# A change to a kernel

A Trainium2 kernel in raw Bass. Each change is traced through the code before it is run; then its result is given, and at the end why.

## The inputs

From the reference program:

~~~python
D_MODEL = 1024
BATCH = 1
SEQ = 256
DEPTH = 2
GRID_W = 64
CTX_LEN = 256
HEAD_DIM = 64
N_Q_HEADS = 8
N_KV_HEADS = 2
Q_PER_KV = N_Q_HEADS // N_KV_HEADS
ATTN_WIDTH = N_Q_HEADS * HEAD_DIM
KV_WIDTH = N_KV_HEADS * HEAD_DIM
N_FOURIER_GROUPS = 8
FOURIER_GROUP_DIM = 64
FOURIER_WIDTH = N_FOURIER_GROUPS * FOURIER_GROUP_DIM
MIX_WIDTH = ATTN_WIDTH + FOURIER_WIDTH
IN_WIDTH = ATTN_WIDTH + 2 * KV_WIDTH + FOURIER_WIDTH
WINDOW = 128
BLOCK = 128
FFN_HIDDEN = -(-8 * D_MODEL // (3 * 256)) * 256
ROPE_THETA = 10000.0
ROPE_PAIRS_PER_AXIS = HEAD_DIM // 4
RMS_EPS = 1e-6
N_MOD = 6
NEG_INF = -1e30
CHUNK = 64
D_RWKV = D_MODEL // 2
RWKV_HEAD = 64
RWKV_HEADS = D_RWKV // RWKV_HEAD
LORA_W = 64
LORA_A = 64
LORA_V = 32
LORA_G = 160
RWKV_GN_EPS = 64e-5
D_MLSTM = D_MODEL // 2
MLSTM_HEADS = 4
MLSTM_HEAD = D_MLSTM // MLSTM_HEADS
CONV_W = 4
MLSTM_NORM_EPS = 1e-5
D_FF = ((8 * D_MODEL // 3 + 255) // 256) * 256
NORM_EPS = 1e-6
HALF = 0.5
N_GATE = 2 * D_MODEL
def setup_inputs(seed=0):
    out = dict(first_inputs(seed))
    for name, value in second_inputs(seed + 1).items():
        if name != "x":
            out[name + "_2"] = value
    return out
def setup_inputs(seed=0):
    import zlib
    import numpy as np
    out = dict(_drawn_inputs(seed))
    spreads = {}
    factors = {'sink': 8.0,
     'rw_w_up_2': 4.106,
     'rw_a0_2': 3.311,
     'rw_k_k_2': 4.796,
     'rw_k_a_2': 2.863,
     'rw_gn_w_2': 3.502,
     'rw_gn_b_2': 7.171,
     'vres_bias_2': 62.32,
     'ml_conv_b_2': 8.0,
     'ml_i_bias_2': 64.0,
     'ml_norm_w_2': 3.248,
     'vres_down_2': 8.0,
     'vres_up_2': 8.0,
     'ffn2_norm_2': 3.263}
    for name, (base, spread) in spreads.items():
        noise = np.random.default_rng([zlib.crc32(name.encode()), seed]).standard_normal(out[name].shape)
        drawn = base * np.exp(spread * noise) if base else spread * noise
        out[name] = __import__('jax').numpy.asarray(drawn.astype(out[name].dtype))
    for name, factor in factors.items():
        out[name] = (out[name] * factor).astype(out[name].dtype)
    return out
~~~

## The kernel

This version passes the check below. Parts that the changes do not touch are left out, as marked.

~~~python
from contextlib import ExitStack
import numpy as np
import concourse.bass as bass
from concourse import mybir
F32 = mybir.dt.float32
F32R = mybir.dt.float32r
ALU = mybir.AluOpType
ACT = mybir.ActivationFunctionType
AX_X = mybir.AxisListType.X
P = 128
D = 1024
T = 256
KD = D // P
LAYERS = 2
FFN = 2816
FT = FFN // P
NMOD = 6 * KD
HD = 64
QT = 4
# ... lines 20 to 22 left out
RMS_EPS, GN_EPS, ML_EPS = 1e-6, 64e-5, 1e-5
R0, K0, V0, XWA, XG, MISC, MQ, MK, MO, GA, GB, MV = 0, 4, 8, 12, 13, 14, 15, 19, 23, 27, 35, 43
ZT = MV
# ... lines 26 to 32 stand in the diff
A_B1.append(A_B1[0] + B1_LAYER)
PROJ2, BR2, OUT2 = 24, 4, 4
B2_LAYER = FT + PROJ2 + BR2 + OUT2 + FT
# ... lines 36 to 41 stand in the diff
        out[name] = (at, at + w)
        at += w
    return out, at
# ... lines 45 to 52 left out
V, V_N = spans([("c", 2 * KD), ("b_ada", LAYERS * NMOD)]
               + [(f"{n}{l}", KD) for n in ("pre_mix", "post_mix", "pre_ffn", "post_ffn", "ffn1", "mix", "ffn2",
                                            "conv_b", "tap0", "tap1", "tap2", "tap3") for l in range(LAYERS)]
               + [("final", KD)]
               + [(f"mu{l}", MIXED) for l in range(LAYERS)]
               + [(f"{n}{l}", QT) for n in ("w0", "a0", "k_k", "k_a", "r_k", "gn_w", "gn_b", "ml_w")
                  for l in range(LAYERS)]
               + [("vbias1", QT)] + [(f"{n}{l}", 1) for n in ("ib", "fb") for l in range(LAYERS)]
               + [("sink", LAYERS * 8)])
SM, SM_N = spans([("waup", 512), ("gup", 512), ("mup", 512)])
def constants():
# ... lines 64 to 77 left out
    norm = 1.0 / np.sqrt(T * HD)
    two = np.kron(np.eye(2), np.ones((HD, HD)))
    chc, chs = (np.kron(np.eye(2), f(ch) * norm) for f in (np.cos, np.sin))
# ... lines 81 to 104 left out
    c2 = dict(ident=np.eye(P), ones=np.ones((P, P)), headones=two, headsum=headsum.reshape(P, -1),
# ... lines 106 to 119 left out
def program(nc, wa, wd, c1_in, c2_in, vec_in, small_in, four_in, x_in, ctx_in, out):
    with ExitStack() as ctx:
        def sb(name, *shape, dtype=F32):
            return ctx.enter_context(nc.sbuf_tensor(name, [P, *shape], dtype))
        def sem(name):
            return ctx.enter_context(nc.semaphore(name))
# ... lines 126 to 129 left out
        nsq = sb("nsq", KD, T)
# ... lines 131 to 134 left out
        c2 = sb("c2", C2_N)
        vec = sb("vec", V_N)
# ... lines 137 to 142 left out
        with nc.sbuf_tensor("work", [P, WORK], F32) as work:
# ... lines 144 to 149 left out
        ps = ctx.enter_context(nc.psum_tensor("ps", [P, 8, 512], F32))
# ... lines 151 to 181 left out
        xc = place(KD, T)
# ... lines 183 to 186 left out
        mix = work[:, shared:shared + KD * 2 * T].rearrange("p (a b) -> p a b", b=2 * T)
        c1 = place(C1_N)
        wfour = place(LAYERS * QT, P)
# ... lines 190 to 195 left out
        diff = work[:, slot0:slot0 + 15 * T].rearrange("p (a b) -> p a b", b=T)
# ... lines 197 to 208 left out
        am = work[:, slot0:slot0 + 2 * 384].rearrange("p (a b) -> p a b", b=384)
        ee = work[:, slot0 + 768:slot0 + 2 * 768].rearrange("p (a b) -> p a b", b=384)
        pm = work[:, slot0 + 1536:slot0 + 3 * 768].rearrange("p (a b) -> p a b", b=384)
        dn = work[:, slot0 + 2304:slot0 + 2304 + 512].rearrange("p (a b) -> p a b", b=T)
        ems = work[:, slot0 + 2816:slot0 + 2816 + 512].rearrange("p (a b) -> p a b", b=T)
        hN = work[:, slot0 + 3328:slot0 + 3328 + 1024].rearrange("p (a b) -> p a b", b=T)
        hc = work[:, slot0 + 4352:slot0 + 4352 + 1024].rearrange("p (a b) -> p a b", b=T)
        rows4 = z[:, MQ:MQ + 2 * QT, 1:T + 1]
        ya, yb = gg, bhc
        inv_norm = rows4[0:8, 0, :]
        umix = nsq
# ... lines 220 to 227 stand in the diff
            sem(n) for n in ("norm_sq", "norm_sum", "norm_rt", "norm_rstd", "norm_scaled", "norm_out"))
        proj_ready, proj_free = sem("proj_ready"), sem("proj_free")
        hi_a, hi_d, v_ready, hh_ready, hl_ready = (
            sem(n) for n in ("hi_a", "hi_d", "v_ready", "hh_ready", "hl_ready"))
        gu_done, dn_done, sg_ready, hid_mul, hid_rounded, hid_ready, ffn_out = (
            sem(n) for n in ("gu_done", "dn_done", "sg_ready", "hid_mul", "hid_rounded", "hid_ready", "ffn_out"))
        resid = sem("resid")
        rope_rot, rope_sin, rope_cos, rope_out = (sem(n) for n in ("rope_rot", "rope_sin", "rope_cos", "rope_out"))
        fo_dft, fo_fu, fo_ch, fo_fm, fo_w, fo_out = (
            sem(n) for n in ("fo_dft", "fo_fu", "fo_ch", "fo_fm", "fo_w", "fo_out"))
        at_sc, at_s, at_mx, at_nm, at_exp, at_den, at_rd, at_pn, at_tr, at_pt, at_pv, at_o = (
            sem(f"at_{n}") for n in ("sc", "s", "mx", "nm", "exp", "den", "rd", "pn", "tr", "pt", "pv", "o"))
        z_zero, kab = sem("z_zero"), sem("kab")
        rw_v, rw_a, rw_p, vres_v, vres_a, vres_p, lev_v, lev_a, lev_p, lev_g, ch_v, ch_a, ch_p = (
            sem(n) for n in ("rw_v", "rw_a", "rw_p", "vres_v", "vres_a", "vres_p", "lev_v", "lev_a", "lev_p", "lev_g",
                             "ch_v", "ch_a", "ch_p"))
        ml_v, ml_a, ml_p = (sem(n) for n in ("ml_v", "ml_a", "ml_p"))
        mh_arg, mh_s, mh_em, mh_nd, mh_am, mh_pm, mh_ee, mh_ems, mh_dn, mh_abs, mh_rc, mh_h = (
            sem(f"mh_{n}") for n in ("arg", "s", "em", "nd", "am", "pm", "ee", "ems", "dn", "abs", "rc", "h"))
        br_ready, br_part, br_free = (sem(n) for n in ("br_ready", "br_part", "br_free"))
        RV = Steps(["diff", "mix", "lw", "scan", "kk", "kq", "rnmax", "rn", "kkn", "b", "ka", "kp", "rkr", "bon", "l0",
# ... lines 249 to 258 left out
        MVS = Steps(["c0", "c1", "c2", "c3", "mn", "lf", "F", "g", "M", "nm", "fm", "hc", "rec", "hs", "yb"])
# ... lines 260 to 263 left out
        for l in range(LAYERS):
            order += [("pre_mix", l, 0), ("pre_mix", l, 1)]
            order += [("post_mix", l, 0), ("pre_ffn", l, 0), ("post_ffn", l, 0)]
            if l == 0:
                order += [("post_mix", l, 1), ("pre_ffn", l, 1), ("post_ffn", l, 1)]
        for l in range(LAYERS):
            order += [("ffn1", l, 0), ("mix", l, 0), ("ffn2", l, 0)]
        order.append(("final", 0, 0))
        n_two = {}
        for i, key in enumerate(order):
            n_id[key] = i
            if key[0] in ("pre_mix", "post_mix", "post_ffn"):
                n_two[key] = len(n_two)
# ... lines 277 to 287 stand in the diff
        for l in range(LAYERS):
            base = A_B2[l] + FT
            stages += [(f"ffn{3 + 2 * l}", A_B2[l], FT, 3 + 2 * l),
# ... lines 291 to 293 left out
        chunk0, n = {}, 0
        for name, _, count, _ in stages:
            chunk0[name] = n
            n += count
        tile0, first0, n, m = {}, {}, 0, 0
        for name, count in ([(f"{s}1{l}", t) for l in range(LAYERS) for s, t in (("proj", 10), ("out", KD))]
                            + [(f"proj2{l}", ZT + QT) for l in range(LAYERS)]):
# ... lines 301 to 309 stand in the diff
            elif value > 0:
                eng.wait_ge(semaphore, value)
        def shift_of(l, part, which):
            return lambda k: mod[:, l * NMOD + part * KD + k, which:which + 1]
        def gain_of(l, i, which):
            return lambda k: gain[:, l, i, k, which:which + 1]
        def token_cols(l, which):
            return slice(which * T, which * T + T)
# ... lines 318 to 325 stand in the diff
                sp.dma_start(ring_a[:, slot].rearrange("p a b c -> p (a b c)"), src).then_inc(a_loaded[slot], 16)
            def load_d(d, slot, src, wait=True):
                if wait:
                    sp.wait_ge(d_used, d - 1)
                sp.dma_start(ring_d[:, slot].rearrange("p a b -> p (a b)"), src).then_inc(d_loaded[slot], 16)
            for name, first, count, call in stages:
                c0 = chunk0[name]
                if call is None:
                    i = 0
# ... lines 335 to 340 stand in the diff
                        with sp.Fori(0, pairs) as n:
                            for u in range(2):
                                load_a(n * 2 + (c0 + i + u), (c0 + i + u) % 2,
# ... lines 344 to 353 left out
                with sp.Fori(0, (FT - 4) // 2) as n:
# ... lines 355 to 362 left out
            sp.wait_ge(norm_out, n_id[("final", 0, 0)] + 1)
            sp.dma_start(out, hn[:, :, :]).then_inc(out_stored, 16)
            sp.wait_ge(out_stored, 16)
        @block.gpsimd
        def _(pool):
            pool.wait_ge(norm_out, n_id[("post_ffn", 1, 0)] + 1)
            pool.wait_ge(fo_out, 3 * QT)
            nc.gpsimd.memset(z[:, :, 0:1], 0.0).then_inc(z_zero, 1)
            for l in range(LAYERS):
                if l:
                    pool.wait_ge(rw_p, RP.at("lg", l - 1))
                pool.dma_start(small, small_in[l]).then_inc(small_loaded, 16)
                for i, m in enumerate(LEVELS):
# ... lines 376 to 379 left out
                        pool.wait_ge(rw_v, RV.at("art", l))
                    nc.gpsimd.tensor_tensor(
                        units(aoff), units(at_), const(f"lev{m}")[:, None, :].to_broadcast([P, UNITS, CHUNK]),
# ... lines 383 to 398 stand in the diff
                if n:
                    act.wait_ge(norm_rstd, n)
                nc.scalar.activation(nrt[:, :], ps[:, 6, 0:T], ACT.Sqrt, bias=const("eps_rms"),
                                     scale=1.0 / D).then_inc(norm_rt, 1)
            def round_a(call, f, i=None):
                c, t = chunk0[f"ffn{call}"] + f, call * FT + f
                n = 16 * (c // 2 + 1)
                act.wait_ge(a_loaded[c % 2], n if i is None else i * 16 + n)
                wait(act, gu_done, t - 1, i)
                for part in range(2):
                    nc.scalar.copy(w_hi[:, f % 2, part], ring_a[:, c % 2, part]).then_inc(hi_a, 1)
            def round_d(call, f, i=None):
                d = call * FT + f
                n = 16 * (d // 2 + 1)
                act.wait_ge(d_loaded[d % 2], n if i is None else i * 16 + n)
                wait(act, dn_done, d - 1, i)
                nc.scalar.copy(d_hi[:, f % 2], ring_d[:, d % 2]).then_inc(hi_d, 1)
            def ffn(call, modulated=None):
                for k in range(KD):
                    act.wait_ge(v_ready, call * KD + k + 1)
                    if modulated is None:
                        nc.scalar.copy(h_hi[:, k, :], hn[:, k, :]).then_inc(hh_ready, 1)
                    else:
                        gains, shift = modulated
                        nc.scalar.activation(nsq[:, k, :], hn[:, k, :], ACT.Identity, scale=gains(k), bias=shift(k))
                        nc.scalar.activation(h_hi[:, k, :], hn[:, k, :], ACT.Identity, scale=gains(k), bias=shift(k))\
# ... lines 425 to 438 left out
                with act.Fori(0, FT // 2 - 2) as i:
# ... lines 440 to 443 left out
            def tile_ready(stage, i):
                if i % 2 or i == ZT + QT - 1:
                    act.wait_ge(a_used, chunk0[stage] + i // 2 + 1)
                else:
                    act.wait_ge(proj_ready, first0[stage] + i // 2 + 1)
            def empty(stage, i, dst, cols=slice(0, T)):
                tile_ready(stage, i)
                src = ps[:, 4 + (tile0[stage] + i) % 2, cols]
                if len(dst.shape) == 3:
                    src = src.rearrange("p (a b) -> p a b", b=P)
                nc.scalar.copy(dst, src).then_inc(proj_free, 1)
            def fourier(call, l, which):
                for j in range(QT):
                    act.wait_ge(fo_dft, call * QT + j + 1)
                    nc.scalar.copy(fu[:, j, :], ps[:, j, :]).then_inc(fo_fu, 1)
                for j in range(QT):
                    act.wait_ge(fo_ch, call * QT + j + 1)
                    nc.scalar.copy(fm[:, j, :], ps[:, j, 0:T]).then_inc(fo_fm, 1)
                for j in range(QT):
                    act.wait_ge(fo_w, call * QT + j + 1)
                    nc.scalar.copy(mixin[:, QT + j, token_cols(l, which)], ps[:, j, T:2 * T]).then_inc(fo_out, 1)
            def attention(call, l, which):
# ... lines 466 to 475 left out
                def turned(u):
# ... lines 477 to 480 left out
                    nc.scalar.copy(pt[:, u % 2, 0:n_keys // P, :],
                                   ps[:, 2 + u % 2, 0:n_keys].rearrange("p (a b) -> p a b", b=P)).then_inc(at_pt, 1)
                def out_pair(w):
                    blk, j = w // 4, w % 4
                    act.wait_ge(at_pv, call * 16 + 2 * w + 2)
                    nc.scalar.copy(mixin[:, j, which * T + blk * P:which * T + (blk + 1) * P],
                                   ps[:, 6 + w % 2, 0:P]).then_inc(at_o, 1)
                for u in range(16 + 4):
                    if u < 16:
                        exps(u)
                    if 1 <= u <= 16:
# ... lines 492 to 507 stand in the diff
                    act.wait_ge(norm_out, n_id[("post_ffn", 0, 0)] + 1)
                norm(("pre_mix", l, 0), x[:, :, :])
                if l:
                    act.wait_ge(norm_out, n_id[("post_ffn", 0, 1)] + 1)
                norm(("pre_mix", l, 1), xc)
# ... lines 513 to 515 left out
                nc.scalar.copy(raw[:, 0, 0:T], ps[:, bank, 0:T])
                nc.scalar.copy(kall[:, T:2 * T], ps[:, bank, T:2 * T]).then_inc(proj_free, 1)
                for j in range(QT):
                    empty(stage, 1 + j, raw[:, 1 + j, 0:n_q], slice(0, n_q))
                empty(stage, 1 + QT, v_tok, slice(0, 2 * T))
                for j in range(QT):
                    empty(stage, 2 + QT + j, u_tok[:, 0:n_blk, j * P:(j + 1) * P], slice(0, n_blk * P))
# ... lines 523 to 527 left out
                for j in range(KD):
                    empty(f"out1{l}", j, mix[:, j, 0:n_q], slice(0, n_q))
                for which in ([0, 1] if l == 0 else [0]):
                    act.wait_ge(proj_free, tile0[f"out1{l}"] + KD)
                    norm(("post_mix", l, which), mix[:, :, token_cols(l, which)])
                    act.wait_ge(norm_out, n_id[("post_mix", l, which)] + 1)
                    call = 2 * l + which
# ... lines 535 to 553 stand in the diff
                    act.wait_ge(z_zero, 1)
                else:
                    act.wait_ge(br_free, KD * l)
                def tiles(first, count):
                    with act.Fori(0, count // 2) as i:
# ... lines 559 to 568 left out
                act.wait_ge(rw_v, RV.at("mix", l))
# ... lines 570 to 584 left out
                nc.scalar.copy(gg, ps[:, 6:8, :].rearrange("p a (b t) -> p (a b) t", t=T)).then_inc(rw_a, 1)
# ... lines 586 to 602 left out
                def to_tokens(dst, banks):
                    src = ps[:, banks:banks + 2, :].rearrange("p b (u c) -> p (b u) c", c=P)
# ... lines 605 to 611 left out
                nc.scalar.activation(nsq[:, :, :], nsq[:, :, :], ACT.Silu).then_inc(ml_a, 1)
# ... lines 613 to 641 left out
                nc.scalar.activation(hN, hc, ACT.Square).then_inc(ml_a, 1)
# ... lines 643 to 647 left out
                for i in range(len(LEVELS)):
                    step = l * len(LEVELS) + i
                    for half in range(2):
                        act.wait_ge(lev_p, LP.at(f"w{half}", step))
                        nc.scalar.copy(units(ws)[:, half * 8:half * 8 + 8, :],
                                       ps[:, half, :].rearrange("p (u t) -> p u t", t=CHUNK)).then_inc(lev_a, 1)
                for c in range(NC_):
                    step = l * NC_ + c
                    act.wait_ge(ch_p, CP.at("r", step))
                    nc.scalar.copy(rr[:, :, c * CHUNK:(c + 1) * CHUNK],
# ... lines 658 to 660 left out
                                     scale=1.0 / HD).then_inc(rw_a, 1)
                act.wait_ge(rw_p, RP.at("yT", l))
                src = ps[0:64, 4:8, :].rearrange("p b (u c) -> p (b u) c", c=P)
# ... lines 664 to 705 stand in the diff
                nc.vector.reciprocal(rstd[:, :], nrt[:, :]).then_inc(norm_rstd, 1)
                dve.wait_ge(norm_rstd, n + 1)
                for k in range(KD):
                    ins = nc.vector.scalar_tensor_tensor(dst[:, k, :], src[:, k, :], gains(k), rstd[:, :],
                                                         ALU.mult, ALU.mult)
                if shift is None and onto is None:
                    ins.then_inc(norm_out, 1)
                    return
                ins.then_inc(norm_scaled, 1)
                dve.wait_ge(norm_scaled, n_two[key] + 1)
                if shift is not None:
                    to, add = shift
                    for k in range(KD):
                        ins = nc.vector.tensor_scalar(to[:, k, :], dst[:, k, :], add(k), None, ALU.add)
                    ins.then_inc(norm_out, 1)
                else:
                    nc.vector.tensor_tensor(onto, onto, dst[:, :, :], ALU.add).then_inc(norm_out, 1)
            def rest_a(call, f, i=None):
                c, t = chunk0[f"ffn{call}"] + f, call * FT + f
                for part in range(2):
                    n = 2 * t + part + 1
                    dve.wait_ge(hi_a, n if i is None else i * 4 + n)
                    ins = nc.vector.tensor_tensor(w_lo[:, f % 2, part], ring_a[:, c % 2, part],
                                                  w_hi[:, f % 2, part].bitcast(F32), ALU.subtract)
# ... lines 730 to 735 left out
            def norm_split(key, src, call, gains=None):
                n = n_id[key]
# ... lines 738 to 741 left out
                for k in range(KD):
                    if gains is None:
                        ins = nc.vector.tensor_tensor(hn[:, k, :], src[:, k, :], rstd[:, :], ALU.mult)
                    else:
                        ins = nc.vector.scalar_tensor_tensor(hn[:, k, :], src[:, k, :], gains(k), rstd[:, :],
                                                             ALU.mult, ALU.mult)
                    ins.then_inc(v_ready, 1)
                whole = nsq if gains is None else hn
                for k in range(KD):
                    dve.wait_ge(hh_ready, call * KD + k + 1)
                    if gains is not None:
# ... lines 753 to 755 left out
            def ffn(call):
# ... lines 757 to 775 left out
                with dve.Fori(0, FT // 2 - 2) as i:
# ... lines 777 to 780 left out
            def attention(call, l, which):
                n_keys = 2 * T if which == 0 else T
                def scores(u):
# ... lines 784 to 787 left out
                    if which == 0:
                        ins = nc.vector.scalar_tensor_tensor(
                            s_sb[:, r, :], ps[:, r, :], HD ** -0.5, const1("win")[:, blk * 2 * T:(blk + 1) * 2 * T],
                            ALU.mult, ALU.add)
# ... lines 792 to 799 left out
                def normalise(u):
                    g, r = call * 16 + u, u % 2
                    dve.wait_ge(at_exp, g + 1)
                    nc.vector.tensor_tensor(tiny[:, r, 4:5], tiny[:, r, 2:3], tiny[:, r, 3:4], ALU.add)\
                        .then_inc(at_den, 1)
                    dve.wait_ge(at_den, g + 1)
                    nc.vector.reciprocal(tiny[:, r, 5:6], tiny[:, r, 4:5]).then_inc(at_rd, 1)
                    dve.wait_ge(at_rd, g + 1)
                    if g >= 2:
# ... lines 809 to 827 stand in the diff
                nc.vector.tensor_tensor(rtmp, rot, sin, ALU.mult).then_inc(rope_sin, 1)
                nc.vector.tensor_tensor(raw[:, :, 0:T], raw[:, :, 0:T], cos, ALU.mult).then_inc(rope_cos, 1)
                dve.wait_ge(rope_sin, l + 1)
                dve.wait_ge(rope_cos, l + 1)
                nc.vector.tensor_tensor(kall[:, 0:T], raw[:, 0, 0:T], rtmp[:, 0, :], ALU.add)
                nc.vector.tensor_tensor(qr, raw[:, 1:5, 0:T], rtmp[:, 1:5, :], ALU.add).then_inc(rope_out, 1)
# ... lines 834 to 842 stand in the diff
                    norm(("post_mix", l, which), mixed, gain_of(l, 1, which), hn, onto=res)
# ... lines 844 to 854 stand in the diff
            for l in range(LAYERS):
# ... lines 856 to 864 stand in the diff
                dve.wait_ge(proj_free, p0 + MIXED)
                nc.vector.tensor_tensor(diff, z[:, 0:MIXED, 0:T], z[:, 0:MIXED, 1:T + 1], ALU.subtract)\
                    .then_inc(rw_v, 1)
                v("diff", l)
                for k in range(MIXED):
                    rows = slice(0, P) if k != MISC else slice(0, 32)
                    zz = z[rows, k, 1:T + 1]
                    ins = nc.vector.scalar_tensor_tensor(zz, diff[rows, k, :], vcol(f"mu{l}", k)[rows], zz,
                                                         ALU.mult, ALU.add)
                ins.then_inc(rw_v, 1)
                dve.wait_ge(proj_free, p0 + MK + QT)
                for tap in range(4):
                    if tap:
                        dve.wait_ge(ml_v, MVS.at(f"c{tap - 1}", l))
                    for k in range(2 * QT):
                        zz = z[:, MQ + k, 1:T + 1 - tap]
                        if tap == 0:
                            ins = nc.vector.tensor_scalar(nsq[:, k, :], zz, vcol(f"tap3{l}", k),
                                                          vcol(f"conv_b{l}", k), ALU.mult, ALU.add)
                        else:
                            ins = nc.vector.scalar_tensor_tensor(nsq[:, k, tap:T], zz, vcol(f"tap{3 - tap}{l}", k),
                                                                 nsq[:, k, tap:T], ALU.mult, ALU.add)
# ... lines 887 to 890 left out
                for j in range(QT):
                    ins = nc.vector.tensor_tensor_scan(lcum[:, j, :], const("restart"), lw[:, j, :], 0.0,
                                                       ALU.mult, ALU.add)
                ins.then_inc(rw_v, 1)
                v("mix", l)
# ... lines 896 to 902 left out
                else:
# ... lines 904 to 908 left out
                    nc.vector.tensor_tensor(zv, zv, e1, ALU.add).then_inc(vres_v, 1)
# ... lines 910 to 959 left out
                nc.vector.tensor_tensor_scan(row(5), ones_row, row(4), 0.0, ALU.mult, ALU.add).then_inc(ml_v, 1)
                m("F")
                nc.vector.scalar_tensor_tensor(row(6), ps[0:4, 6, 0:T], vcol(f"ib{l}", 0)[0:4], row(5),
                                               ALU.add, ALU.subtract).then_inc(ml_v, 1)
# ... lines 964 to 967 left out
                nc.vector.tensor_tensor(row(1), row(5), row(7), ALU.add).then_inc(ml_v, 1)
# ... lines 969 to 997 left out
                nc.vector.scalar_tensor_tensor(hc, wide(0), -1.0 / P, hN, ALU.mult, ALU.add).then_inc(ml_v, 1)
# ... lines 999 to 1041 left out
                for c in range(NC_):
# ... lines 1043 to 1057 left out
                    if c:
                        dve.wait_ge(ch_v, CV.at("nu", step))
                        nc.vector.tensor_tensor(state[:, (c + 1) % 2], sp_, sdec, ALU.add).then_inc(ch_v, 1)
# ... lines 1061 to 1070 left out
                nc.vector.tensor_tensor(units(yy), yps, wide_stat(1), ALU.add).then_inc(rw_v, 1)
# ... lines 1072 to 1080 left out
                for j in range(QT):
                    ins = nc.vector.tensor_scalar(tmp[:, j, :], tmp[:, j, :], vcol(f"gn_w{l}", j),
                                                  vcol(f"gn_b{l}", j), ALU.mult, ALU.add)
                ins.then_inc(rw_v, 1)
                v("gn", l)
                nc.vector.tensor_tensor(tmp, tmp, bon, ALU.add).then_inc(rw_v, 1)
# ... lines 1087 to 1089 left out
                for n in range(KD):
                    r = l * KD + n
                    if n % 2:
                        dve.wait_ge(a_used, chunk0[f"br{l}"] + n // 2 + 1)
                    else:
                        dve.wait_ge(br_ready, r // 2 + 1)
                    nc.vector.tensor_tensor(umix[:, n, :], ps[:, 4 + n % 2, 0:T], z[:, GA + n, 1:T + 1], ALU.mult)\
                        .then_inc(br_part, 1)
                    nc.vector.tensor_tensor(xs[:, n % 2, :], ps[:, 4 + n % 2, T:2 * T], z[:, GB + n, 1:T + 1], ALU.mult)\
                        .then_inc(br_part, 1)
                    dve.wait_ge(br_part, 2 * r + 2)
                    nc.vector.tensor_tensor(umix[:, n, :], umix[:, n, :], xs[:, n % 2, :], ALU.add).then_inc(br_free, 1)
# ... lines 1102 to 1126 stand in the diff
                for k in range(KD):
# ... lines 1128 to 1154 stand in the diff
                hi, lo, to_hi, to_lo = parts
                nc.tensor.matmul(out, hi, to_hi, start=start, stop=False, skip_group_check=True)
                nc.tensor.matmul(out, hi, to_lo, start=False, stop=False, skip_group_check=True)
                return nc.tensor.matmul(out, lo, to_hi, start=False, stop=stop, skip_group_check=True)
            def ffn(call, key):
                c0, d0 = chunk0[f"ffn{call}"], call * FT
                def gate_up(f, i=None):
# ... lines 1162 to 1165 left out
                    for part in range(2):
                        for k in range(KD):
                            if f == 0 and part == 0:
                                if k < KD - 1:
                                    pe.wait_ge(hl_ready, call * (KD - 1) + k + 1)
                                else:
                                    pe.wait_ge(norm_out, n_id[key] + 1)
                            mm = split_product(ps[:, 4 + f % 2, part * T:part * T + T],
                                               (w_hi[:, f % 2, part, k, :], w_lo[:, f % 2, part, k, :],
# ... lines 1175 to 1189 left out
                with pe.Fori(0, (FT - 2) // 2) as i:
# ... lines 1191 to 1196 left out
            def project(stage, i, h, cols):
                p, slot = tile0[stage] + i, (chunk0[stage] + i // 2) % 2
                if i % 2 == 0:
                    chunk_here(chunk0[stage] + i // 2, slot)
# ... lines 1201 to 1206 left out
            def project_tokens(stage, i, h, blocks):
                p, slot = tile0[stage] + i, (chunk0[stage] + i // 2) % 2
# ... lines 1209 to 1240 left out
            def attention(call, l, which):
# ... lines 1242 to 1245 left out
                def scores(u):
                    g, blk, j, kv = call * 16 + u, u // 8, u // 2 % 4, u % 2
                    half = slice(kv * HD, kv * HD + HD)
# ... lines 1249 to 1262 left out
                def values(u):
                    g, w, kv = call * 16 + u, u // 2, u % 2
                    half = slice(kv * HD, kv * HD + HD)
# ... lines 1266 to 1273 left out
                for u in range(18):
                    if u < 16:
                        scores(u)
                    if 1 <= u <= 16:
# ... lines 1278 to 1288 stand in the diff
                norm(("pre_mix", l, 1))
                pe.wait_ge(norm_out, n_id[("pre_mix", l, 1)] + 1)
                stage, n_q = f"proj1{l}", (2 * T, T)[l]
                for i in range(10):
                    if i == 0:
                        project(stage, i, h2, slice(0, 2 * T))
                    elif i <= QT:
                        project(stage, i, h2, slice(0, n_q))
                    else:
# ... lines 1298 to 1303 stand in the diff
                        mm.then_inc(rope_rot, 1)
                for which in ([0, 1] if l == 0 else [0]):
# ... lines 1306 to 1314 stand in the diff
                for which in ([0, 1] if l == 0 else [0]):
                    norm(("post_mix", l, which))
                    norm(("pre_ffn", l, which))
                    ffn(2 * l + which, ("pre_ffn", l, which))
                    norm(("post_ffn", l, which))
            heads = [(slice(0, 64), 0), (slice(64, 128), 1)]
            for l in range(LAYERS):
                norm(("ffn1", l, 0))
                ffn(3 + 2 * l, ("ffn1", l, 0))
                norm(("mix", l, 0))
                pe.wait_ge(norm_out, n_id[("mix", l, 0)] + 1)
                p0, c0 = tile0[f"proj2{l}"], chunk0[f"proj2{l}"]
                def tiles(first, count):
                    with pe.Fori(0, count // 4) as i:
# ... lines 1329 to 1341 left out
                pe.wait_ge(small_loaded, 16 * (l + 1))
                half = lambda j: slice(j % 2 * T, j % 2 * T + T)
                cols = lambda j: slice(j * P, j * P + P)
# ... lines 1345 to 1557 left out
def lay_out(a):
# ... lines 1559 to 1570 left out
    for l in range(LAYERS):
        w = a["w_in_2"][l]
        at = 0
        part = {}
# ... lines 1575 to 1594 left out
    vec = {"c": np.stack([a["c"][0].reshape(KD, P), a["c_ctx"].reshape(KD, P)], 1).reshape(-1, P).T,
# ... lines 1596 to 1599 left out
        for name, src in (("pre_mix", "norm_pre_mix"), ("post_mix", "norm_post_mix"), ("pre_ffn", "norm_pre_ffn"),
                          ("post_ffn", "norm_post_ffn"), ("ffn1", "ffn1_norm_2"), ("mix", "mix_norm_2"),
                          ("ffn2", "ffn2_norm_2"), ("conv_b", "ml_conv_b_2"), ("w0", "rw_w0_2"), ("a0", "rw_a0_2"),
                          ("k_k", "rw_k_k_2"), ("k_a", "rw_k_a_2"), ("r_k", "rw_r_k_2"), ("gn_w", "rw_gn_w_2"),
                          ("gn_b", "rw_gn_b_2"), ("ml_w", "ml_norm_w_2")):
# ... lines 1605 to 1608 left out
        for name, src in (("ib", "ml_i_bias_2"), ("fb", "ml_f_bias_2")):
            vec[f"{name}{l}"] = np.concatenate([a[src][l], zeros(P - 4)])[:, None]
    vec = np.concatenate([vec[n] for n in V], 1)
# ... lines 1612 to 1616 left out
    c1, c2 = constants()
# ... lines 1618 to 1631 left out
~~~

## The check

Each version is built for the chip and then run in the instruction-level simulator with its race detector on. The run must end, and the outputs must be finite and agree with the reference within bounds. A version can fail by a data race, a semaphore race, a deadlock, NaN or inf, wrong values, a read of memory that it has not written, or a refusal by the build. The simulator fills memory that was never written with NaN and refuses most reads of bytes that still belong to an earlier tile.

## Change 1, to the kernel above

~~~diff
--- before.py
+++ after.py
@@ -26,7 +26,8 @@
 MIXED = MISC + 1
 XG2, IROW, FROW, VROW = 0, 32, 64, 96
 A_ADA = 0
-ADA = NMOD // 2
+ADA_FIRST = KD
+ADA_REST = NMOD // 2 - KD
 A_B1 = [LAYERS * NMOD // 2]
 PROJ1, OUT1 = 5, 4
 B1_LAYER = PROJ1 + OUT1 + FT
@@ -36,6 +37,7 @@
 A_B2 = [A_B1[1] + B1_LAYER, A_B1[1] + B1_LAYER + B2_LAYER]
 N_A = A_B2[1] + B2_LAYER
 WORK = 33200
+PIECES = 4
 def spans(widths):
     at, out = 0, {}
     for name, w in widths:
@@ -220,8 +222,8 @@
         a_loaded = [sem("a_loaded0"), sem("a_loaded1")]
         d_loaded = [sem("d_loaded0"), sem("d_loaded1")]
         a_used, d_used = sem("a_used"), sem("d_used")
-        in_loaded, const_loaded, small_loaded, out_stored = (
-            sem(n) for n in ("in_loaded", "const_loaded", "small_loaded", "out_stored"))
+        in_loaded, vec_loaded, c2_loaded, const_loaded, small_loaded, out_stored = (
+            sem(n) for n in ("in_loaded", "vec_loaded", "c2_loaded", "const_loaded", "small_loaded", "out_stored"))
         cs_ready, ada_row, ada_turned, ada_free, gain_ready = (
             sem(n) for n in ("cs_ready", "ada_row", "ada_turned", "ada_free", "gain_ready"))
         norm_sq, norm_sum, norm_rt, norm_rstd, norm_scaled, norm_out = (
@@ -277,11 +279,12 @@
         ffns = [(0, 0), (0, 1), (1, 0)] + [(2, 0), (3, 0), (4, 0), (5, 0)]
         a_dram_ffn = [A_B1[0] + PROJ1 + OUT1, A_B1[1] + PROJ1 + OUT1,
                       A_B2[0], A_B2[0] + FT + PROJ2 + BR2 + OUT2, A_B2[1], A_B2[1] + FT + PROJ2 + BR2 + OUT2]
-        stages = [("ada0", A_ADA, ADA, None)]
+        ada_parts = [ADA_FIRST, ADA_REST + ADA_FIRST, ADA_REST]
+        ada_from = [sum(ada_parts[:i]) for i in range(4)]
+        stages = [("ada0", A_ADA, ada_parts[0], None)]
         for l in range(LAYERS):
             stages.append((f"proj1{l}", A_B1[l], PROJ1, None))
-            if l == 0:
-                stages.append(("ada1", A_ADA + ADA, ADA, None))
+            stages.append((f"ada{l + 1}", A_ADA + ada_from[l + 1], ada_parts[l + 1], None))
             stages.append((f"out1{l}", A_B1[l] + PROJ1, OUT1, None))
             for call in ([0, 1] if l == 0 else [2]):
                 stages.append((f"ffn{call}", a_dram_ffn[ffns[call][0]], FT, call))
@@ -301,9 +304,12 @@
             tile0[name], first0[name] = n, m
             n += count
             m += count // 2
-        ADA_STEPS = range(2, 2 + ADA // 2)
-        def ada_chunk(which, u):
-            return which * (ADA // 2) + u - 2
+        def ada_step(l, which, u):
+            steps = ada_parts[l + 1] // (LAYERS - l)
+            return ada_from[l + 1] + which * steps + u - 2 if 2 <= u < 2 + steps else None
+        def ada_chunk(g):
+            part = max(i for i in range(3) if ada_from[i] <= g)
+            return chunk0[f"ada{part}"] + g - ada_from[part]
         def wait(eng, semaphore, value, i=None):
             if i is not None:
                 eng.wait_ge(semaphore, i * 2 + value)
@@ -318,8 +324,6 @@
         block = ctx.enter_context(nc.Block())
         @block.sync
         def _(sp):
-            sp.dma_start(x[:, :, :], x_in).then_inc(in_loaded, 16)
-            sp.dma_start(xc, ctx_in).then_inc(in_loaded, 16)
             def load_a(c, slot, src, wait=True):
                 if wait:
                     sp.wait_ge(a_used, c - 1)
@@ -335,6 +339,8 @@
                     if c0 == 0:
                         load_a(0, 0, wa[first], wait=False)
                         load_a(1, 1, wa[first + 1], wait=False)
+                        sp.dma_start(x[:, :, :], x_in).then_inc(in_loaded, 16)
+                        sp.dma_start(xc, ctx_in).then_inc(in_loaded, 16)
                         i = 2
                     pairs = (count - i) // 2
                     if pairs:
@@ -383,16 +389,22 @@
                         ALU.mult).then_inc(lev_g, 1)
         @block.scalar
         def _(act):
-            act.dma_start(c2[:, :], c2_in).then_inc(const_loaded, 16)
-            act.dma_start(vec[:, :], vec_in).then_inc(const_loaded, 16)
+            act.dma_start(vec[:, :], vec_in).then_inc(vec_loaded, 16)
+            act.dma_start(c2[:, :], c2_in).then_inc(c2_loaded, 16)
             act.dma_start(c1, c1_in).then_inc(const_loaded, 16)
             act.dma_start(wfour.rearrange("p a b -> p (a b)"), four_in).then_inc(const_loaded, 16)
-            act.wait_ge(const_loaded, 64)
+            act.wait_ge(vec_loaded, 16)
             nc.scalar.activation(cs[:, :, :].rearrange("p k w -> p (k w)"),
                                  vec[:, V["c"][0]:V["c"][1]], ACT.Silu).then_inc(cs_ready, 1)
-            def norm(key, src, call=None):
+            def norm(key, src, call=None, ready=None, also=None):
                 n = n_id[key]
-                nc.scalar.activation(nsq[:, :, :], src, ACT.Square).then_inc(norm_sq, 1)
+                for i in range(PIECES):
+                    k = slice(i * KD // PIECES, (i + 1) * KD // PIECES)
+                    if ready is not None:
+                        act.wait_ge(resid, PIECES * ready + i + 1)
+                    nc.scalar.activation(nsq[:, k, :], src[:, k, :], ACT.Square).then_inc(norm_sq, 1)
+                if also is not None:
+                    also()
                 if call is not None:
                     round_a(call, 0)
                 act.wait_ge(norm_sum, n + 1)
@@ -492,16 +504,17 @@
                         turned(u - 1)
                     if u >= 4 and (u - 3) % 2:
                         out_pair((u - 4) // 2)
-                    if l == 0 and u in ADA_STEPS:
-                        ada(1, ada_chunk(which, u))
-            def ada(l, n, i=None):
-                c, u = chunk0[f"ada{l}"] + n, n % 2
+                    if ada_step(l, which, u) is not None:
+                        ada(ada_step(l, which, u))
+            def ada(g, i=None):
+                c, u = ada_chunk(g), g % 2
                 act.wait_ge(a_used, c + 1 if i is None else i * 2 + (c + 1))
                 nc.scalar.copy(ada_rows[0:2, u, :], ps[0:2, 4 + u, 0:T]).then_inc(ada_row, 1)
-            with act.Fori(0, ADA // 2) as i:
-                ada(0, 0, i)
-                ada(0, 1, i)
+            with act.Fori(0, ADA_FIRST // 2) as i:
+                ada(0, i)
+                ada(1, i)
             act.wait_ge(in_loaded, 32)
+            act.wait_ge(c2_loaded, 16)
             fcall = acall = 0
             for l in range(LAYERS):
                 if l:
@@ -535,19 +548,15 @@
                     norm(("pre_ffn", l, which), x[:, :, :] if which == 0 else xc, call)
                     ffn(call, (gain_of(l, 2, which), shift_of(l, 3, which)))
                     act.wait_ge(dn_done, (call + 1) * FT)
-                    nc.scalar.copy(mix[:, :, token_cols(l, which)],
-                                   ps[:, 0:4, :].rearrange("p a (b t) -> p (a b) t", t=T)).then_inc(ffn_out, 1)
-                    act.wait_ge(ffn_out, call + 1)
-                    norm(("post_ffn", l, which), mix[:, :, token_cols(l, which)])
+                    acc = ps[:, 0:4, :].rearrange("p a (b t) -> p (a b) t", t=T)
+                    norm(("post_ffn", l, which), acc, also=lambda: nc.scalar.copy(
+                        mix[:, :, token_cols(l, which)], acc).then_inc(ffn_out, 1))
             for l in range(LAYERS):
                 if l == 0:
                     act.wait_ge(norm_out, n_id[("post_ffn", 1, 0)] + 1)
-                else:
-                    act.wait_ge(resid, 3 * l)
-                norm(("ffn1", l, 0), x[:, :, :], 3 + 2 * l)
+                norm(("ffn1", l, 0), x[:, :, :], 3 + 2 * l, ready=3 * l - 1 if l else None)
                 ffn(3 + 2 * l)
-                act.wait_ge(resid, 3 * l + 1)
-                norm(("mix", l, 0), x[:, :, :])
+                norm(("mix", l, 0), x[:, :, :], ready=3 * l)
                 stage = f"proj2{l}"
                 p0, c0, f0 = tile0[stage], chunk0[stage], first0[stage]
                 if l == 0:
@@ -664,42 +673,41 @@
                 for h in range(2):
                     ins = nc.scalar.copy(units(tmp)[h * 64:h * 64 + 64, :, :], src[:, :, h * 64:h * 64 + 64])
                 ins.then_inc(rw_a, 1)
-                act.wait_ge(resid, 3 * l + 2)
-                norm(("ffn2", l, 0), x[:, :, :], 4 + 2 * l)
+                norm(("ffn2", l, 0), x[:, :, :], 4 + 2 * l, ready=3 * l + 1)
                 ffn(4 + 2 * l)
-            act.wait_ge(resid, 3 * LAYERS)
-            norm(("final", 0, 0), x[:, :, :])
+            norm(("final", 0, 0), x[:, :, :], ready=3 * LAYERS - 1)
         @block.vector
         def _(dve):
-            dve.wait_ge(const_loaded, 64)
+            dve.wait_ge(vec_loaded, 16)
             for l in range(LAYERS):
                 ka0, ka1 = V[f"k_a{l}"]
                 ins = nc.vector.tensor_scalar(omka[:, l * QT:(l + 1) * QT], vec[:, ka0:ka1], -1.0, 1.0,
                                               ALU.mult, ALU.add)
             ins.then_inc(kab, 1)
             b0 = V["b_ada"][0]
-            def ada(l, n, i=None):
-                g, u, at = l * ADA + n, n % 2, (l * ADA + n) * 2
+            def ada(g, i=None):
+                u, at = g % 2, g * 2
                 dve.wait_ge(ada_turned, g + 1 if i is None else i * 2 + (g + 1))
                 to = slice(at, at + 2) if i is None else bass.ds(i * 4 + at, 2)
                 bias = slice(b0 + at, b0 + at + 2) if i is None else bass.ds(i * 4 + (b0 + at), 2)
                 nc.vector.tensor_tensor(
                     mod[:, to, :], ps[:, 4 + u, T:T + 4].rearrange("p (a b) -> p a b", b=2),
                     vec[:, bias][:, :, None].to_broadcast([P, 2, 2]), ALU.add).then_inc(ada_free, 1)
-            def gains(l):
-                dve.wait_ge(ada_free, (l + 1) * ADA)
-                for i, (part, name, plus) in enumerate([(1, "pre_mix", 1.0), (2, "post_mix", 0.0),
-                                                        (4, "pre_ffn", 1.0), (5, "post_ffn", 0.0)]):
+            def gains(done, which):
+                dve.wait_ge(ada_free, ada_from[done])
+                parts = [(1, "pre_mix", 1.0), (2, "post_mix", 0.0), (4, "pre_ffn", 1.0), (5, "post_ffn", 0.0)]
+                for l, i in which:
+                    part, name, plus = parts[i]
                     v0, v1 = V[f"{name}{l}"]
                     ins = nc.vector.scalar_tensor_tensor(
                         gain[:, l, i], mod[:, l * NMOD + part * KD:l * NMOD + (part + 1) * KD, :], plus,
                         vec[:, v0:v1][:, :, None].to_broadcast([P, KD, 2]), ALU.add, ALU.mult)
                 ins.then_inc(gain_ready, 1)
-                dve.wait_ge(gain_ready, l + 1)
-            with dve.Fori(0, ADA // 2) as i:
-                ada(0, 0, i)
-                ada(0, 1, i)
-            gains(0)
+                dve.wait_ge(gain_ready, done)
+            with dve.Fori(0, ADA_FIRST // 2) as i:
+                ada(0, i)
+                ada(1, i)
+            gains(1, [(0, 0)])
             def norm(key, src, gains, dst, shift=None, onto=None):
                 n = n_id[key]
                 dve.wait_ge(norm_rt, n + 1)
@@ -809,19 +817,21 @@
                         dve.wait_ge(at_tr, g - 1)
                     nc.vector.tensor_scalar(pn[:, r, 0:n_keys], probs[:, r, 0:n_keys], tiny[:, r, 5:6], None,
                                             ALU.mult).then_inc(at_pn, 1)
-                for u in range(17):
+                for u in range(18):
                     if u < 16:
                         scores(u)
-                    if u >= 1:
+                    if 1 <= u <= 16:
                         normalise(u - 1)
-                    if l == 0 and u in ADA_STEPS and ada_chunk(which, u):
-                        ada(1, ada_chunk(which, u) - 1)
+                    g = ada_step(l, which, u)
+                    if g is not None and g > ada_from[l + 1]:
+                        ada(g - 1)
             acall = 0
             for l in range(LAYERS):
                 if l == 0:
                     dve.wait_ge(in_loaded, 32)
                 norm(("pre_mix", l, 0), x, gain_of(l, 0, 0), hn, shift=(h2[:, :, 0:T], shift_of(l, 0, 0)))
                 norm(("pre_mix", l, 1), xc, gain_of(l, 0, 1), hn, shift=(h2[:, :, T:2 * T], shift_of(l, 0, 1)))
+                dve.wait_ge(const_loaded, 32)
                 cos, sin = (const1(n)[:, None, :].to_broadcast([P, 5, T]) for n in ("cos", "sin"))
                 dve.wait_ge(rope_rot, l + 1)
                 rot = ps[:, 0:3, :].rearrange("p a (b t) -> p (a b) t", t=T)[:, 0:5, :]
@@ -834,9 +844,8 @@
                 for which in ([0, 1] if l == 0 else [0]):
                     attention(acall, l, which)
                     acall += 1
-                if l == 0:
-                    ada(1, ADA - 1)
-                    gains(1)
+                ada(ada_from[l + 2] - 1)
+                gains(l + 2, [(l, 1), (l, 2), (l, 3)] + ([(1, 0)] if l == 0 else []))
                 for which in ([0, 1] if l == 0 else [0]):
                     res = x[:, :, :] if which == 0 else xc
                     mixed = mix[:, :, token_cols(l, which)]
@@ -844,11 +853,17 @@
                     dve.wait_ge(norm_out, n_id[("post_mix", l, which)] + 1)
                     norm_split(("pre_ffn", l, which), res, 2 * l + which)
                     ffn(2 * l + which)
+                    dve.wait_ge(ffn_out, 2 * l + which + 1)
                     norm(("post_ffn", l, which), mixed, gain_of(l, 3, which), hn, onto=res)
             def per_channel(name, l):
                 return lambda k: vcol(f"{name}{l}", k)
             def v(name, l):
                 dve.wait_ge(rw_v, RV.at(name, l))
+            def half_onto_x():
+                for b in range(PIECES):
+                    xx = x[:, 2 * b:2 * b + 2, :]
+                    nc.vector.scalar_tensor_tensor(xx, ps[:, b, :].rearrange("p (a t) -> p a t", t=T), 0.5, xx,
+                                                   ALU.mult, ALU.add).then_inc(resid, 1)
             def wide(bank):
                 return ps[:, bank:bank + 2, :].rearrange("p a (b t) -> p (a b) t", t=T)
             dve.wait_ge(norm_out, n_id[("post_ffn", 1, 0)] + 1)
@@ -856,9 +871,8 @@
                 norm_split(("ffn1", l, 0), x, 3 + 2 * l, per_channel("ffn1", l))
                 ffn(3 + 2 * l)
                 dve.wait_ge(dn_done, (4 + 2 * l) * FT)
-                acc = ps[:, 0:4, :].rearrange("p a (b t) -> p (a b) t", t=T)
-                nc.vector.scalar_tensor_tensor(x[:, :, :], acc, 0.5, x[:, :, :], ALU.mult, ALU.add).then_inc(resid, 1)
-                dve.wait_ge(resid, 3 * l + 1)
+                half_onto_x()
+                dve.wait_ge(resid, PIECES * (3 * l + 1))
                 norm(("mix", l, 0), x, per_channel("mix", l), hn)
                 zr, zk, zv = (z[:, a:a + QT, 1:T + 1] for a in (R0, K0, V0))
                 p0 = tile0[f"proj2{l}"]
@@ -1102,25 +1116,24 @@
                 for n in range(KD // 2):
                     dve.wait_ge(a_used, chunk0[f"out2{l}"] + n + 1)
                     xx = x[:, 2 * n:2 * n + 2, :]
-                    ins = nc.vector.tensor_tensor(xx, xx, ps[:, n, :].rearrange("p (a b) -> p a b", b=T), ALU.add)
-                ins.then_inc(resid, 1)
-                dve.wait_ge(resid, 3 * l + 2)
+                    nc.vector.tensor_tensor(xx, xx, ps[:, n, :].rearrange("p (a b) -> p a b", b=T), ALU.add)\
+                        .then_inc(resid, 1)
+                dve.wait_ge(resid, PIECES * (3 * l + 2))
                 norm_split(("ffn2", l, 0), x, 4 + 2 * l, per_channel("ffn2", l))
                 ffn(4 + 2 * l)
                 dve.wait_ge(dn_done, (5 + 2 * l) * FT)
-                nc.vector.scalar_tensor_tensor(x[:, :, :], acc, 0.5, x[:, :, :], ALU.mult, ALU.add).then_inc(resid, 1)
-                dve.wait_ge(resid, 3 * l + 3)
+                half_onto_x()
+                dve.wait_ge(resid, PIECES * (3 * l + 3))
             norm(("final", 0, 0), x, lambda k: vcol("final", k), hn)
         @block.tensor
         def _(pe):
-            pe.wait_ge(const_loaded, 64)
             ones, ident = const("ones"), const("ident")
             def chunk_here(c, slot, i=None):
                 n = 16 * (c // 2 + 1)
                 pe.wait_ge(a_loaded[slot], n if i is None else i * 16 + n)
             pe.wait_ge(cs_ready, 1)
-            def ada(l, n, i=None):
-                c, g, u = chunk0[f"ada{l}"] + n, l * ADA + n, n % 2
+            def ada(g, i=None):
+                c, u = ada_chunk(g), g % 2
                 chunk_here(c, c % 2, i)
                 if g >= 2:
                     pe.wait_ge(ada_free, g - 1 if i is None else i * 2 + (g - 1))
@@ -1128,27 +1141,28 @@
                     mm = nc.tensor.matmul(ps[0:2, 4 + u, 0:T].rearrange("p (a b) -> p a b", b=P), cs[:, k, :],
                                           ring_a[:, c % 2, :, k, :], start=(k == 0), stop=(k == KD - 1))
                 mm.then_inc(a_used, 1)
-            def ada_turn(l, n, i=None):
-                g, u = l * ADA + n, n % 2
+            def ada_turn(g, i=None):
+                u = g % 2
                 pe.wait_ge(ada_row, g + 1 if i is None else i * 2 + (g + 1))
                 for h in range(2):
                     mm = nc.tensor.matmul(ps[:, 4 + u, T + 2 * h:T + 2 * h + 2], ada_rows[0:2, u, h * P:(h + 1) * P],
                                           ident[0:2, 0:2], start=True, stop=True)
                 mm.then_inc(ada_turned, 1)
-            ada(0, 0)
-            ada(0, 1)
-            ada_turn(0, 0)
-            with pe.Fori(0, ADA // 2 - 1) as i:
+            ada(0)
+            ada(1)
+            pe.wait_ge(c2_loaded, 16)
+            ada_turn(0)
+            with pe.Fori(0, ADA_FIRST // 2 - 1) as i:
                 for u in range(2):
-                    ada(0, 2 + u, i)
-                    ada_turn(0, 1 + u, i)
-            ada_turn(0, ADA - 1)
+                    ada(2 + u, i)
+                    ada_turn(1 + u, i)
+            ada_turn(ADA_FIRST - 1)
             def norm(key):
                 n = n_id[key]
-                pe.wait_ge(norm_sq, n + 1)
                 if n:
                     pe.wait_ge(norm_rt, n)
                 for k in range(KD):
+                    pe.wait_ge(norm_sq, PIECES * n + k * PIECES // KD + 1)
                     mm = nc.tensor.matmul(ps[:, 6, 0:T], ones, nsq[:, k, :], start=(k == 0), stop=(k == KD - 1))
                 mm.then_inc(norm_sum, 1)
             def split_product(out, parts, start, stop):
@@ -1278,11 +1292,11 @@
                         turn(u - 1)
                     if u >= 2:
                         values(u - 2)
-                    if l == 0 and u in ADA_STEPS:
-                        n = ada_chunk(which, u)
-                        ada(1, n)
-                        if n:
-                            ada_turn(1, n - 1)
+                    g = ada_step(l, which, u)
+                    if g is not None:
+                        ada(g)
+                        if g > ada_from[l + 1]:
+                            ada_turn(g - 1)
             fcall = 0
             for l in range(LAYERS):
                 norm(("pre_mix", l, 0))
@@ -1298,6 +1312,7 @@
                         project_tokens(stage, i, h2, 4 if i == QT + 1 else n_q // P)
                     if i == 6:
                         pe.wait_ge(proj_free, tile0[stage] + 5)
+                        pe.wait_ge(const_loaded, 32)
                         for j in range(5):
                             mm = nc.tensor.matmul(ps[:, j // 2, j % 2 * T:j % 2 * T + T], const1("rot"), raw[:, j, 0:T],
                                                   start=True, stop=True)
@@ -1306,9 +1321,8 @@
                     fourier(fcall, l, which)
                     attention(fcall, l, which)
                     fcall += 1
-                if l == 0:
-                    ada_turn(1, ADA - 1)
-                    pe.wait_ge(ada_free, LAYERS * ADA)
+                ada_turn(ada_from[l + 2] - 1)
+                pe.wait_ge(ada_free, ada_from[l + 2])
                 pe.wait_ge(at_o, fcall * 8)
                 for i in range(KD):
                     project(f"out1{l}", i, mixin, slice(0, n_q))
~~~

### Trace

1. Hunks in order.
 - Constants: `ADA` is split into `ADA_FIRST` = 8 and `ADA_REST` = 16; `PIECES` = 4.
 - Semaphores: `vec_loaded` and `c2_loaded` are added; `const_loaded` now covers c1 and wfour.
 - Stages: ada0, proj10, ada1, out10 and so on, with ada2 after proj11. `ada_step` and `ada_chunk` are rewritten.
 - sync: the x and ctx loads come after the first two `ring_a` loads.
 - scalar: vec is loaded first; `norm` squares in four pieces, each with an optional `resid` wait; `also` carries the `mix` copy; post_ffn squares straight from PSUM banks 0-3.
 - vector: `ada`/`gains` are reindexed, the attention loop has 18 trips, `half_onto_x` and the out2 addition increment `resid` four times each, and there is a wait on `ffn_out`.
 - tensor: `ada` is reindexed, constant waits are moved, and `norm` waits on `norm_sq` per piece.

2. Ada counts. NMOD = 48, so the parts are [8, 24, 16] and `ada_from` is [0, 8, 32, 48]. At l=0 there are 12 steps per call: g = 8..19 for which 0 and 20..31 for which 1, at u = 2..13. At l=1 there are 16: g = 32..47 at u = 2..17. The tensor and vector loops of 18 and the scalar loop of 20 all reach u=17. Chunk starts are ada0 0, proj10 8, ada1 13, so g=8 is chunk 13 in ring slot 1, and `chunk_here(c, c % 2, i)` takes the slot from c. Bank parity uses g consistently on all three engines.

3. Could the ada pipeline lock? At trip u, tensor `ada(g)` waits `ada_free` >= g-1, which vector's `ada(g-2)` supplies at its trip u-1. That needs `ada_turned` g-1, issued by tensor at trip u-1 after the scalar row of trip u-2. At the end, u=17 gives `ada(47)` and `ada_turn(46)`, then `ada_turn(ada_from[3] - 1)` = 47; vector runs `ada(46)` inside and `ada(47)` after. Before the loops, 8 rows are turned: 0, then 1..6 in three trips of two, then 7. No cycle.

4. Gains. Chunk g fills columns 2g and 2g+1. Eight chunks give columns 0..15, parts 0 and 1 of layer 0, enough for `gains(1, [(0, 0)])` and its shift. After 32, columns 0..63 hold all of layer 0 and parts 0-1 of layer 1, which `gains(2, ...)` uses with (1,0). After 48, the rest. `gain_ready` reaches 1, 2, 3. Consistent.

5. Does anyone read a constant before its load? Tensor waits `c2_loaded` before the first `ada_turn`, which reads `ident`; scalar waits it before `eps_rms`. Tensor waits `const_loaded` 32 before `const1("rot")`, ahead of fourier, and vector waits 32 before `cos`. Vector's first reads are of vec, behind `vec_loaded` 16. Each wait takes the full total of its semaphore, so completions of two DMAs cannot be confused.

6. Split squares. Piece i covers k = 2i, 2i+1, and tensor waits `PIECES * n + k * PIECES // KD + 1`: k=0,1 need 4n+1, k=6,7 need 4n+4. All norms contribute four increments, so the count holds. Bank 6 is still guarded by `norm_rt` n.

7. post_ffn from PSUM. `acc` is read by four Squares and then the copy, after `dn_done`. ScalarE may read PSUM. Vector reads `mixed` after `dve.wait_ge(ffn_out, 2 * l + which + 1)`. Tensor's concurrent write is to bank 6, not banks 0-3. The lambda is called inside `norm`, before `which` changes. Closed.

8. `resid` counts: ffn1 gives 4, out2 gives 4, ffn2 gives 4, 12 per layer. `ready=3l` for mix needs 12l+1..12l+4; `ready=3l+1` for ffn2 needs 12l+5..12l+8; final needs 21..24. x pieces match `x[:, 2 * b:2 * b + 2, :]`. The numbers are right as far as x goes.

9. But the old wait also protected the destination. What else does Square write over? It writes `nsq[:, k, :]`, and `umix = nsq`. For mix and final the preceding stage is an ffn, whose low parts in this half come from `hn` (`whole = nsq if gains is None else hn`), and the first `half_onto_x` add comes after `dn_done` for the whole call. No reader of `nsq` remains there.

10. For ffn2 the preceding stage is out2. Vector fills `umix[:, n, :]` for n = 0..7, the last write raising `br_free`; the next vector lines are the out2 additions, and scalar's line before `norm(("ffn2", l, 0), ...)` is the yT copy to `tmp`. Neither copies `umix` elsewhere. The tensor lines for out2 are left out, but `umix` is the gated branch result and the only printed candidate for its moving operand.

11. Trace l=0. out2 has `OUT2` = 4 chunks, two output tiles per chunk, one chunk per bank: vector waits `a_used` at `chunk0[out2] + n + 1`, then adds bank n to x pieces 2n, 2n+1. A bank complete after chunk n must hold the sum over all eight k, so every chunk reads `umix[:, 0..7, :]`. With n=0, `a_used` shows only chunk 0 done; vector adds and `resid` becomes 5. Scalar's wait is `PIECES * 1 + 0 + 1` = 5, so it passes.

12. Scalar now squares x[:, 0:2] into `nsq[:, 0:2]`, the bytes of `umix[:, 0]` and `umix[:, 1]`. Tensor still has chunks 1, 2 and 3 to run, each reading those bytes. Does a wait intervene? Scalar waits on nothing but `resid`; tensor's `norm_sq` wait comes in `norm`, after its out2 work, and holds back no scalar write. Before the change `act.wait_ge(resid, 3 * l + 2)` came after all four chunks, since the increment sat on the last addition. The Trainium skill's architecture overview says engines run in parallel and synchronize only through semaphores, and that unsynced concurrent access to one memory is a hazard.

13. Likewise n=1 releases `nsq[:, 2:4]` while chunks 2 and 3 are outstanding, and n=2 releases `nsq[:, 4:6]` before chunk 3. Only the last piece is safe. If tensor runs late, the later x channels also get squares instead of `umix`, so values would suffer too.

14. Weighing: ada indexing, constant loads, gains and the PSUM squares close. The fault is the scalar write of `nsq` against the tensor reads of `umix` in out2 of layer 0, unordered on every schedule. The race detector should report it before values are compared. The reservation is that the out2 matmul lines are unseen, though the printed neighbours leave no other reader or copy. Forecast: a data race.

Verdict before the run: it fails with a data race (chance of passing: 5 in 100).

### Result

The version failed with a data race.

~~~text
RaceCondition: Single-core race (core 0)
WRITE(nsq) without proper synchronization with prior op READ(nsq) which is PE instruction #9337, but this WRITE is only synchronized with PE instructions through #9328.
Prior Instruction I-10532 :  PE Matmult out=[dt.float32@ps_set+768:[[4096, 128], [1, 256]]] in=[dt.float32@nsq_set:[[2048, 128], [1, 256]], dt.float32@ring_a_set+3072:[[4096, 128], [1, 128]]] start_tensor_calc=True stop_tensor_calc=False tile_size=(128, 128) tile_position=(0, 0) 
Current Instruction I-2363 : ACT Activation wait:S[resid]>=5 out=[dt.float32@nsq_set:[[2048, 128], [1, 512]]] in=[dt.float32@x_set:[[2048, 128], [1, 512]], 0, 1, 0] func=ActivationFunctionType.Square  update:S[norm_sq]++1
~~~

## Trying a fix

Steps 10 to 12 found it: Activation I-2363 passes `S[resid]>=5` and overwrites `nsq`, while Matmult I-10532, PE #9337, writing `ps_set+768` in bank 1, still reads it. PE is ordered only through #9328. While they write over `umix`, the repair must order these squares after all `OUT2` chunks.

~~~diff
--- before.py
+++ after.py
@@ -674,4 +674,5 @@
                     ins = nc.scalar.copy(units(tmp)[h * 64:h * 64 + 64, :, :], src[:, :, h * 64:h * 64 + 64])
                 ins.then_inc(rw_a, 1)
+                act.wait_ge(a_used, chunk0[f"out2{l}"] + OUT2)
                 norm(("ffn2", l, 0), x[:, :, :], 4 + 2 * l, ready=3 * l + 1)
                 ffn(4 + 2 * l)
~~~

Vector already awaits this same count of `a_used` for its last addition (n = 3), so the count is reachable and marks the end of the fourth chunk. Tensor works in order, so every read of `umix` precedes the first Square, in both layers. The tensor engine needs nothing from scalar's ffn2 norm to finish out2, so no cycle arises. The mix, ffn1 and final norms follow an ffn and need no such wait. A second fault hidden in left-out lines is the main risk. Chance of passing: 87 in 100.

The patched version passed the check.

The pass bears out that ordering ffn2's Squares after out2's last reads cures the fault, in the simulator only: the patched version was not run on a chip. While `umix = nsq` stands, each Square must follow out2's last read of the bytes it overwrites, and by step 11 that read lies in the last chunk. Given up is the overlap of these Squares with out2's matmuls; the split `resid` stays. A destination of their own would also do, if left-out lines leave room.

## Why change 1 failed

A Square may start only when its source is ready and its destination is free; for the first three pieces of ffn2's norm the new `resid` counts show the first alone. Before the change, `act.wait_ge(resid, 3 * l + 2)` stood behind an increment on the last addition, after all four chunks, and so protected the alias too.

A chip would be exposed too (not run): the Trainium skill's architecture overview says engines synchronize only through semaphores and unsynced concurrent access to one memory is a real hazard.

The trace in hindsight. The forecast was right. Steps 11 and 12 decided it, and the run bears them out. Recounted: ada parts 8, 24, 16; 12 and 16 steps; ranges 12l+5 to 12l+8 and 21 to 24. Step 10 rested on left-out matmul lines, taking `umix` as out2's moving operand; the message's PE read of `nsq` settles that. The late values of step 13 were not observed. The patched version passed with the ada, constant-load and PSUM hunks in place, as steps 2 to 7 expected, though none was tested alone.

To carry over. When one completion wait is split into finer ones, check what the old wait protected besides its source: here the Square's destination was, under another name, an operand of matmuls still to run.
